# A change to a kernel

A Trainium2 kernel in raw Bass. Each change is traced through the code before it is run; then its result is given, and at the end why.

## The inputs

From the reference program:

~~~python
D_MODEL = 1024
BATCH = 1
SEQ = 256
DEPTH = 1
HEAD_DIM = 64
RWKV_HEADS = 6
RWKV_W = RWKV_HEADS * HEAD_DIM
D_DECAY_LORA = 64
D_AAA_LORA = 64
D_GATE_LORA = 128
RWKV_SPLITS = (RWKV_W, RWKV_W, RWKV_W, D_DECAY_LORA, D_AAA_LORA, D_GATE_LORA)
RWKV_COLS = sum(RWKV_SPLITS)
GN_EPS = 64e-5
NSA_Q_HEADS = 6
NSA_KV_GROUPS = 2
NSA_Q_PER_KV = NSA_Q_HEADS // NSA_KV_GROUPS
NSA_W = NSA_Q_HEADS * HEAD_DIM
NSA_KV_W = NSA_KV_GROUPS * HEAD_DIM
NSA_N_BRANCH = 3
NSA_SPLITS = (NSA_W,) + (NSA_KV_W,) * 6 + (NSA_Q_HEADS * NSA_N_BRANCH,)
NSA_COLS = sum(NSA_SPLITS)
CMP_LEN = 32
CMP_STRIDE = 16
CMP_HIDDEN = 128
SEL_LEN = 64
SEL_TOPK = 16
WINDOW = 512
Q_BLOCK = 64
FORCED_BONUS = 1e3
NEG_INF = -1e30
S5_GROUPS = 16
S5_CH = 16
S5_W = S5_GROUPS * S5_CH
S5_STATE = 64
DT_MIN = 0.001
DT_MAX = 0.1
D_MIX = RWKV_W + NSA_W + S5_W
N_IN = RWKV_COLS + NSA_COLS + S5_W
D_FF = 2816
CONV_W = 3
PLE_DIM = 256
NORM_EPS = 1e-6
DEPTH_2 = 2
N_POOL_LAYERS = DEPTH_2 // 2
ATTN_BLOCK = 128
def setup_inputs(seed=0):
    out = dict(first_inputs(seed))
    for name, value in second_inputs(seed + 1).items():
        if name != "x":
            out[name + "_2"] = value
    return out
def setup_inputs(seed=0):
    import zlib
    import numpy as np
    out = dict(_drawn_inputs(seed))
    spreads = {}
    factors = {'post_mix_norm': 3.738,
     'pre_ffn_norm': 3.498,
     'post_ffn_norm': 4.765,
     'rw_k_k': 7.73,
     'rw_k_a': 4.228,
     'rw_gn_w': 4.828,
     'rw_gn_b': 4.522,
     'cmp_pe_k': 64.0,
     'cmp_pe_v': 8.0,
     's5_lam_re': 64.0,
     's5_lam_im': 25.6,
     's5_log_dt': 26.544,
     's5_b_re': 36.896,
     's5_b_im': 35.752,
     's5_c_re': 36.808,
     's5_c_im': 36.28,
     'conv_b': 3.578,
     'ple_norm': 8.0,
     'ada_b_2': 3.27,
     'norm1_g_2': 7.089,
     'norm2_g_2': 4.892,
     'pool_scale_2': 3.654,
     'kv_norm_g_2': 8.0,
     'kv_ada_b_2': 8.0,
     'ffn_conv_b_2': 8.0}
    for name, (base, spread) in spreads.items():
        noise = np.random.default_rng([zlib.crc32(name.encode()), seed]).standard_normal(out[name].shape)
        drawn = base * np.exp(spread * noise) if base else spread * noise
        out[name] = __import__('jax').numpy.asarray(drawn.astype(out[name].dtype))
    for name, factor in factors.items():
        out[name] = (out[name] * factor).astype(out[name].dtype)
    return out
~~~

## The kernel

This version passes the check below. Parts that the changes do not touch are left out, as marked.

~~~python
import itertools
import math
from contextlib import ExitStack
import concourse.bass as bass
from concourse import mybir
F32 = mybir.dt.float32
F32R = mybir.dt.float32r
ALU = mybir.AluOpType
ACT = mybir.ActivationFunctionType
AX = mybir.AxisListType
P = 128
T = 256
D = 1024
KT = D // P
FF = 2816
FT = FF // P
# ... lines 17 to 50 left out
    def settle(self):
        for signal, value in self.open.values():
            self.eng.wait_ge(signal, value)
        self.open = {}
def two_block_kernel(nc, a, out):
    ctx = ExitStack()
    with ctx:
# ... lines 58 to 119 left out
            flat = arena[:, off:off + n]
            return flat if len(dims) == 1 else shaped(flat, *dims)
        def parts(name, off, *dims):
            assert off + math.prod(dims) <= ARENA
            return place(name, ARENA0 + off, F32R, *dims)
        banks = ctx.enter_context(nc.psum_tensor("banks", [P, BANKS, 512], F32))
        xtok = at(0, 2, D)
        stage = at(2048, 6, P)
        ptok = at(2816, 2, T)
        zs = at(0, RW_TILES, T)
        kcs = at(2816, 4, T)
        kd = at(3840, 4, T)
        qT = at(4864, 3, T)
        vtok = at(5632, 2, T)
        gate = at(6144, 2, 18)
        uT = at(6208, 2, T)
        lora_w = at(6720, 384)
        g2_w = at(7104, 384)
        cw2 = at(7488, 3, HD)
        M0 = 7680
        tabC, tabS = at(M0, 8, T), at(M0 + 2048, 8, T)
        BT = at(M0 + 4096, 2, 2, P)
        CT = at(M0 + 4608, 2, 2, P)
        wglu = at(M0 + 5120, 2, 512)
        s5w = at(M0 + 6144, 2, 5, 2, T)
        s5v = at(M0 + 11264, 24, 8)
        bfull = at(M0 + 11456, 2, 8, 16)
        bmul = at(M0 + 11712, 2, 8, 16)
        bdup = at(M0 + 11968, 2, 8, 2, 16)
        cdup = at(M0 + 12480, 2, 2, P)
        ygel = at(M0 + 12992, 2, T)
        s5g = at(M0 + 13504, 2, T)
        powr = at(M0 + 14016, 2, 8)
        ptmp = at(M0 + 14032, 2, 8, P)
        assert M0 + 16080 <= ARENA
        nsc = at(M0 + 17664, 2, 2, T)
        gate_rows = ygel[0:18, 0, :]
        npt = at(M0 + 18688, 2, 4, P)
        NB = M0 + 15312
        otok = at(M0 + 14480, 2, 384)
        chid = at(NB, P)
        hid = at(NB + 768, 2, 32)
        kcT = at(NB + 896, 2, NCMP)
        vbd = at(NB + 928, 2, 3, HD)
        csc = at(NB + 1312, 2, 6, 32)
        cst = at(NB + 1696, 2, 4, 6)
        nst = at(NB + 1744, 4, 4, 2)
        cpt = (at(M0 + 14032, 2, P), at(NB + P, 2, P))
        hidv = at(M0 + 14288, 2, 3, 32)
        W = [at(M0 + 768 * i, 3, T) for i in range(12)]
        TM = [[at(M0 + 768 * i, 2, 3, P) for i in range(6)] + [at(M0 + 15360 + 768 * i, 2, 3, P) for i in range(3)],
              [at(o, 2, 3, P) for o in (2816, 3584, 4352, 5664, 6432, M0 + 17664, M0 + 18432)] +
              [place("hn_a", HN, F32, 2, 3, P), place("hn_b", HN + KT * T, F32, 2, 3, P)]]
        KEEP = [[at(M0 + 12288 + 768 * i, 2, 3, P) for i in range(4)],
                [TM[0][4], TM[0][5], TM[1][7], at(768, 2, 3, P)]]
        tok4 = [at(M0 + 9216, 4, 3, P), at(5664, 4, 3, P)]
        AM = [at(M0 + 10752, 3, 2, P), place("am_1", HN + KT * T, F32, 3, 2, P)]
        AU = [at(M0 + 11520, 3, 2, P), at(1536, 3, 2, P)]
        EB, HB = at(M0, 4, 3, P), at(M0 + 1536, 4, 3, P)
        ST = at(2816, 7, 3, P)
        Pend = at(5632, 3, 8)
        assert M0 + 17664 <= ARENA
        HI0 = ARENA - HI_SLOTS * SLOT
# ... lines 183 to 188 stand in the diff
        assert 13312 + FT * T <= HI0
        ct = at(5632, 2, 2, T)
        eT = at(8192, KT, T)
        eb, sqb, yb = at(6656, KT, T), at(8704, KT, T), at(10752, KT, T)
        pu = at(10240, KT, T)
        pv = at(12288, 2, D)
        dk, dv, dq = at(0, 2, 6, T), at(3072, 2, 2, 3, T), at(6144, 2, 6, T)
        late_sums = at(0, 512)
        dsc = [shaped(late[:, 6 * T:9 * T], 2, 3 * P), at(9216, 2, 6 * P)]
        dpt = [(at(18808, 3, P), shaped(late[:, 9 * T:9 * T + 3 * P], 3, P)), (at(10752, 6, P), at(11520, 6, P))]
        attn = at(12288, KT, T)
        dst = at(14336, 4, 3, 2)
        hn2 = at(14400, KT, T)
        hn2_lo, hn2_hi = parts("hn2_lo", 14400, KT, T), parts("hn2_hi", 16448, KT, T)
        assert 18496 + 39 * KT <= 18808 and 18808 + 3 * P <= HI0
        late_pad = at(18496, KT, 39)
        outt = at(0, 2, D)
        dint = at(12288, 2, T)
        wide_sb = at(12800, T)
        def rows(x, pat, **k):
            return x.rearrange(pat, **k)
        vecs = [("pre_mix", rows(a["pre_mix_norm"], "l (j p) -> (l j) p", p=P)),
                ("post_mix", rows(a["post_mix_norm"], "l (j p) -> (l j) p", p=P)),
                ("pre_ffn", rows(a["pre_ffn_norm"], "l (j p) -> (l j) p", p=P)),
                ("post_ffn", rows(a["post_ffn_norm"], "l (j p) -> (l j) p", p=P)),
                ("ple_norm", rows(a["ple_norm"], "l (j p) -> (l j) p", p=P)),
                ("norm1", rows(a["norm1_g_2"], "l (j p) -> (l j) p", p=P)),
                ("norm2", rows(a["norm2_g_2"], "l (j p) -> (l j) p", p=P)),
                ("kv_norm", rows(a["kv_norm_g_2"], "(j p) -> j p", p=P)),
                ("final", rows(a["final_g_2"], "(j p) -> j p", p=P)),
                ("c", rows(a["c_2"], "l (j p) -> (l j) p", p=P)),
                ("pool_scale", rows(a["pool_scale_2"], "l (j p) -> (l j) p", p=P)),
                ("mu", rows(a["shift_mu"], "l (j p) -> (l j) p", p=P)),
                ("w0", rows(a["rw_w0"], "l (j p) -> (l j) p", p=P)),
                ("a0", rows(a["rw_a0"], "l (j p) -> (l j) p", p=P)),
                ("k_k", rows(a["rw_k_k"], "l (j p) -> (l j) p", p=P)),
                ("k_a", rows(a["rw_k_a"], "l (j p) -> (l j) p", p=P)),
                ("r_k", rows(a["rw_r_k"], "l (j p) -> (l j) p", p=P)),
                ("gn_w", rows(a["rw_gn_w"], "l (j p) -> (l j) p", p=P)),
                ("gn_b", rows(a["rw_gn_b"], "l (j p) -> (l j) p", p=P)),
                ("pe_k", rows(a["cmp_pe_k"], "l (j q) d -> (l j) (q d)", q=2)),
                ("pe_v", rows(a["cmp_pe_v"], "l (j q) d -> (l j) (q d)", q=2)),
                ("s5_d", rows(a["s5_d"], "l (j p) -> (l j) p", p=P)),
                ("lam_re", rows(a["s5_lam_re"], "l (j g) n -> (l j) (g n)", g=2)),
                ("lam_im", rows(a["s5_lam_im"], "l (j g) n -> (l j) (g n)", g=2)),
                ("ada_b", rows(a["ada_b_2"], "l (j p) -> (l j) p", p=P)),
                ("kv_ada_b", rows(a["kv_ada_b_2"], "(j p) -> j p", p=P)),
                ("conv_w", rows(a["conv_w"], "l w (j p) -> (l w j) p", p=P)),
                ("conv_b", rows(a["conv_b"], "l (j p) -> (l j) p", p=P)),
                ("fconv_w", rows(a["ffn_conv_w_2"], "l w (j p) -> (l w j) p", p=P)),
                ("fconv_b", rows(a["ffn_conv_b_2"], "l (j p) -> (l j) p", p=P))]
        row0, n = {}, 0
        for name, src in vecs:
            row0[name] = n
            n += src.shape[0]
        assert n <= 6 * P
        row0["log_dt"] = 6 * P
        def col(name, i=0):
            return par[:, row0[name] + i:row0[name] + i + 1]
        def cols(name, n, i=0):
            return par[:, row0[name] + i:row0[name] + i + n]
        omm, hw0, ha0, omka = (lambda i: drv[:, i:i + 1]), (lambda i: drv[:, 11 + i:12 + i]), \
            (lambda i: drv[:, 14 + i:15 + i]), (lambda i: drv[:, 17 + i:18 + i])
        eps_col, gn_eps_col = drv[:, 20:21], drv[:, 22:23]
        def mc(layer, which, i):
            j = 48 * layer + 8 * which + i
            return mod[:, j:j + 1]
# ... lines 256 to 292 left out
        for f in range(3):
# ... lines 294 to 297 left out
            for m in range(4):
                for i in range(3):
                    chunk_src["down", f, m, i] = k256(ffn_down[f], m, 8 * i, min(8 * i + 8, FT))
# ... lines 301 to 333 left out
        def given_back(job):
# ... lines 335 to 346 left out
            if job[0] == "uu" and job[1] > 0:
                return sem("act_split"), FT * job[1] + job[2] + 1
# ... lines 349 to 372 left out
        conv_base = [0, 2 * FT, 3 * FT]
# ... lines 374 to 384 left out
        def _(pe):
# ... lines 386 to 407 left out
                return bank
            def opened(job):
                bank = next_bank()
                numbered(job, bank)
                return banks[:, bank, :]
            def held_back():
                bank = next_bank()
                held.add(bank)
                return bank
            def gathered(i):
                numbered(("acc", i), held_back())
            begun = set()
            def in_turn(key):
                if key not in chunk_no:
                    slot = len(chunk_no) % SLOTS
                    chunk_no[key] = len(chunk_no)
                    landed_count[slot] += 16 * len(chunk_src[key])
                    chunk_landed[key] = (landed[slot], landed_count[slot])
                    if key in split:
                        split_no[key] = len(split_no)
            def chunk(key):
                if key not in begun:
                    in_turn(key)
                    begun.add(key)
                    if key == early[0]:
                        pe.wait_ge(sem("early_hi"), 1)
                    elif key in early:
                        pe.wait_ge(sem("early_lo"), early.index(key))
                    elif key in split:
                        pe.wait_ge(sem("lo_ready"), split_no[key] + 1)
                    else:
                        pe.wait_ge(*chunk_landed[key])
                used_at[key] = job_no[current[0]]
                chunk_used[key] = (psum_ready, used_at[key] + 1)
                if key in split or key in early:
                    k, n = KT if key in early else chunk_src[key][0].shape[1], 0
                    n = chunk_flat(key)[0].shape[1] // k
                    return [shaped(part, k, n) for part in chunk_flat(key)[1:]]
                return chunk_view(key)
            def copied(job):
                pe.wait_ge(*freed(job))
            def mm(o, l, r, start=True, stop=True, **k):
                return nc.tensor.matmul(o, l, r, start=start, stop=stop, **k)
            def close(ins, jobs=1):
                ins.then_inc(psum_ready, jobs)
            def turn(job, pieces):
                b, off = opened(job), 0
                for src in pieces:
                    n, m = src.shape[0], src.shape[1]
                    last = nc.tensor.transpose(b[0:m, off:off + n], src, ident[0:n, 0:n])
                    off += n
                close(last)
            def tile(job, key, c0, rhs, part=0, kts=KT, m=P, first=None, n=T):
                b = opened(job)
                w = chunk(key)[part]
                for k in range(kts):
                    if first:
                        first(k)
                    l = w[:, k, c0:c0 + m]
                    last = mm(b[0:m, 0:n], l, rhs[:, k, :], start=(k == 0), stop=(k == kts - 1))
                close(last)
            def three_passes(o, w, x, start, stop):
                (w_lo, w_hi), (x_lo, x_hi) = w, x
# ... lines 471 to 476 stand in the diff
                for k in range(KT):
                    last = three_passes(b[0:m, 0:T], [v[:, k, c0:c0 + m] for v in w], [v[:, k, :] for v in x],
                                        k == 0, k == KT - 1)
                close(last)
            def split_rows(job, outs, key, x):
                b = opened(job)
                w = chunk(key)
                for cols_, cut in outs:
                    for k in range(KT):
                        last = three_passes(b[:, cols_], [v[:, k, cut] for v in x], [v[:, k, :] for v in w],
                                            k == 0, k == KT - 1)
                close(last)
            def steadied(o, n):
                for _ in range(n):
                    mm(o[:, 0:T], steady[:, :], steady[:, :].unsqueeze(1).broadcast_to([P, 2, P]))
            def first_tiles(rnd, jobs, x, ks=tuple(range(KT)), ms=None, norm=None, idle=0):
                low, high = x
                todo = []
                if norm is not None:
                    b_ms = opened(("ms", norm[0]))
                for job, key, c0 in jobs:
                    b = opened(job)[:, 0:T]
                    todo.append((b, [v[:, :, c0:c0 + P] for v in chunk(key)]))
                steadied(todo[0][0], idle)
                for n, k in enumerate(ks):
                    pe.wait_ge(sem("x_high"), KT * (rnd + 1) + n + 1)
                    for b, (w_lo, w_hi) in todo:
                        mm(b, w_hi[:, k, :], high[:, k, :], start=(n == 0), stop=False)
                        mm(b, w_lo[:, k, :], high[:, k, :], start=False, stop=False)
                for t, (b, (_, w_hi)) in enumerate(todo):
                    for n, k in enumerate(ks):
                        if t == 0:
                            pe.wait_ge(sem("x_split"), KT * (rnd + 1) + n + 1)
                        if t == 0 and n == KT - 1 and norm is not None:
                            mean_square_of(norm[0], b_ms, norm[1], (0,))
                        if t == len(todo) - 1 and n == KT - 1 and ms is not None:
                            gathered(ms)
                        last = mm(b, w_hi[:, k, :], low[:, k, :], start=False, stop=(n == KT - 1))
                    close(last, 2 if ms is not None and t == len(todo) - 1 else 1)
            def mean_square_of(i, b, sq, ks):
                for k in ks:
                    if i == 2:
                        pe.wait_ge(sem("squares_summed"), 1)
                    elif i in SUMMED and k == 0:
                        copied(("acc", i))
                    elif i in SUMMED:
                        pe.wait_ge(sem("squares"), square_base[i] + k + 1)
                    elif k % 2 == 0 or k == KT - 1:
                        pe.wait_ge(sem("squares"), square_base[i] + (1, 1, 2, 2, 3, 3, 4, 5)[k])
                    for s in range(2):
                        last = mm(b[:, s:s + 1], sq[:, k, s * P:s * P + P], ones_mean[:, 0:1],
                                  start=(k == s == 0), stop=(k == KT - 1 or i == 2), skip_group_check=True)
                if ks[-1] == KT - 1 or i == 2:
                    close(last)
                    if i in SUMMED:
                        held.remove(bank_no["acc", i])
            def spread(i, scratch=True):
                for x in range(3 if scratch else 0):
                    opened(("xs", i, x))
                b = opened(("wd", i))
                if i in (3, 5, 6, 7, 8):
                    steadied(b, 5)
                pe.wait_ge(sem("rs_small"), NORM_ORDER.index(i) + 1)
# ... lines 540 to 551 left out
            def last_tile(job, key, x, ms):
# ... lines 553 to 557 left out
                for k in range(KT):
                    last = three_passes(b[:, 0:T], [v[:, k, 128:256] for v in w], [v[:, k, :] for v in x],
# ... lines 560 to 569 left out
            def ada(n=1):
                for _ in range(n):
                    if ada_left:
# ... lines 573 to 582 left out
                        for k in range(KT):
# ... lines 584 to 588 left out
                            last = mm(banks[q:q + 32, ADA_BANK, :], x, w[:, k % 4, :],
                                      start=(first and k < 4), stop=(final and k >= 4), tile_position=(0, q),
                                      skip_group_check=True)
# ... lines 592 to 620 left out
            for k in range(KT):
                pe.wait_ge(sem("x_high"), k + 1)
                for b, (_, w_hi) in todo:
                    mm(b, w_hi[:, k, :], hn_hi[:, k, :], start=(k == 0), stop=False)
            for k in range(KT):
                pe.wait_ge(sem("x_split"), k + 1)
                for b, (_, w_hi) in todo:
                    mm(b, w_hi[:, k, :], hn_lo[:, k, :], start=False, stop=False)
            pe.wait_ge(sem("first_lo"), 1)
            for b, (w_lo, _) in todo:
                for k in range(KT):
                    last = mm(b, w_lo[:, k, :], hn_hi[:, k, :], start=False, stop=(k == KT - 1))
# ... lines 633 to 703 left out
            def compressed_scores():
# ... lines 705 to 707 left out
                for s in range(2):
                    halves = [opened(("cs", s, x)) for x in range(2)]
                    for i in range(3):
                        for x, b in enumerate(halves):
# ... lines 712 to 818 left out
            def gram(name, s):
                lw, rw = {"N": (7, 6), "L": (6, 7), "MT": (8, 6), "Rb": (7, 9), "Rk": (8, 9)}[name]
                cut = slice(s * P, s * P + P)
                halves = [(opened((name, s, p)), slice(64 * p, 64 * p + 64)) for p in range(2)]
                for c in range(3):
                    for b, q in halves:
# ... lines 825 to 900 left out
            def outputs(s):
# ... lines 902 to 904 left out
                for c in range(3):
                    for p in range(2):
                        last = mm(b[64 * p:64 * p + 64, c * P:c * P + P], AU[s][:, c, 1, p * HD:p * HD + HD],
                                  KEEP[s][1][:, p, c, :], start=(c == 0), stop=False, skip_group_check=True)
                for c in range(3):
                    for p in range(2):
                        last = mm(b[64 * p:64 * p + 64, c * P:c * P + P], tok4[s][:, 3, c, p * HD:p * HD + HD],
                                  KEEP[s][2][:, p, c, :], start=False, stop=False, skip_group_check=True)
                copied(("st", 3 if s == 0 else 6))
                copied(("rt", s))
                for q in range(max(1, 4 * s), 4 * s + 4):
                    for c in range(3):
                        o = c * P + 32 * (q % 4)
                        last = mm(b[:, o:o + 32], ST[:, q - 1, c, :], W[9][:, c, 32 * q:32 * q + 32],
                                  start=False, stop=(q == 4 * s + 3), skip_group_check=True)
# ... lines 920 to 983 left out
                copied(("oT", c))
            pe.wait_ge(sem("gn_rec"), 1)
            for c, b in enumerate(gw_banks):
                for s in range(2):
                    for p in range(2):
                        last = mm(b[p * HD:p * HD + HD, s * P:s * P + P],
                                  gn_small[:, 1, c, s, p:p + 1].broadcast_to([P, HD]), ident[:, :])
                close(last)
            def spread_kept(i):
                kept = [held_back() for _ in range(4)]
                for x in range(3):
                    numbered(("xs", i, x), kept[x])
                numbered(("wd", i), kept[3])
                pe.wait_ge(sem("rs_small"), NORM_ORDER.index(i) + 1)
                for s in range(2):
                    last = mm(banks[:, kept[3], s * P:s * P + P], rs_of(i)[:, 2 + s:3 + s].broadcast_to([P, P]), ident[:, :])
                close(last, 4)
                return kept
            projection(0, "out", "out", (hn_lo, hn_hi), (1, sqb), (3, 4, 5, 6, 7, 0, 1, 2))
            ple(2)
            kept = spread_kept(1)
            down_used = [0]
            def last_turn(s, k):
                pe.wait_ge(sem("h_gained"), k + 1)
                o = P * (k % 4)
                return nc.tensor.transpose(last_banks[s, k // 4][:, o:o + P], h_last[:, k, s * P:s * P + P], ident[:, :])
            last_banks = {}
            def ffn(f, first, ms):
                tiles = [((nm, f, 2 * i + x), (nm, f, i), 128 * x) for i in range(FT // 2) for nm in ("ug", "uu")
                         for x in range(2)]
                begin = 4 if f else 3
                first_tiles(first, tiles[:begin], (hn_lo, hn_hi), norm=None if f else (2, sqb), idle=8 if f else 0)
                if f == 0:
                    for bank in kept:
                        held.remove(bank)
                    turn_of[0] = kept[0]
                    spread(2, False)
                    ada_columns()
                for t in tiles[begin:]:
                    split_tile(*t, (hn_lo, hn_hi))
                for m in range(4):
                    if f == 0 and m == 2:
                        b = opened(("ms", 4))
                        pe.wait_ge(sem("eb_sum"), 1)
                        for s in range(2):
                            last = mm(b[:, s:s + 1], hn[:, 0, s * P:s * P + P], ones_mean[:, 0:1], start=(s == 0),
                                      skip_group_check=True)
                        close(last)
                    if f == 0 and m == 3:
                        spread(4, False)
                    if m == 0:
                        gathered(ms[0])
                    outs = [opened(("down", f, 2 * m + i)) for i in range(2)]
                    if m == 3:
                        current_job = current[0]
                        b_ms = opened(("ms", ms[0]))
                        current[0] = current_job
                    for c in range(3):
                        key = ("down", f, m, c)
                        w = chunk(key)
                        n = chunk_src[key][0].shape[1]
                        for i in range(2):
                            for k in range(n):
# ... lines 1047 to 1054 stand in the diff
                            current_job = current[0]
                            for x in range(2):
                                for s in range(2):
                                    last_banks[s, x] = opened(("fin", s, x))
                            current[0] = current_job
                            for k in (0, 1, 2, 4, 5):
                                for s in range(2):
                                    last_turn(s, k)
                        if c < 2:
                            last.then_inc(sem("down_used"), 1)
                            down_used[0] += 1
                            chunk_used[key] = (sem("down_used"), down_used[0])
                            used_at[key] = job_no["down", f, 2 * m] - 0.5
                if f < 2:
                    mean_square_of(ms[0], b_ms, ms[1], (0, 6, 7))
                    spread(ms[0])
                else:
                    mean_square_of(ms[0], b_ms, ms[1], (0, 6))
                    for s in range(2):
                        last_turn(s, 6)
                    mean_square_of(ms[0], b_ms, ms[1], (7,))
                    for k in (3, 7):
                        for s in range(2):
                            close(last_turn(s, k))
            ple(3)
            pe.wait_ge(sem("steady_ready"), 1)
            ffn(0, 1, (3, sqb))
            projection(2, "pg", "pleg", (hn_lo, hn_hi), (5, sqb), idle=13)
            def grouped(gq):
                for i in range(2):
                    copied(("pi", 2 * gq + i))
                for s in range(2):
                    b = opened(("pv", gq, s))
                    w = chunk(("pgrp", 0))[0]
                    for k in range(2):
                        t = 2 * gq + k
                        last = mm(b[:, 0:T], pu[:, t, s * P:s * P + P], w[:, t, :], start=(k == 0), stop=(k == 1))
                    close(last)
            def pooled(gq):
                for m in (2 * gq, 2 * gq + 1):
                    b = opened(("pp", m))
                    if m == 6:
                        steadied(b, 12)
                    if m == 2 * gq:
                        for s in range(2):
                            copied(("pv", gq, s))
                    mm(b[:, 0:BAND0], pv[:, 0, m * P:m * P + P], bands[:, gq, 0:BAND0], stop=False, skip_group_check=True)
                    close(mm(b[:, P:T], pv[:, 1, m * P:m * P + P], bands[:, gq, BAND0:BAND0 + P], start=False,
                             skip_group_check=True))
            tiles = [(("pi", m), ("pin", m // 2), 128 * (m % 2)) for m in range(8)]
            first_tiles(3, tiles[:4], (hn_lo, hn_hi), idle=9)
            split_tile(*tiles[4], (hn_lo, hn_hi))
            pe.wait_ge(sem("bands_ready"), 1)
            grouped(0)
            split_tile(*tiles[5], (hn_lo, hn_hi))
            grouped(1)
            pooled(0)
            split_tile(*tiles[6], (hn_lo, hn_hi))
            pooled(1)
            grouped(2)
            split_tile(*tiles[7], (hn_lo, hn_hi))
            pooled(2)
            grouped(3)
# ... lines 1118 to 1126 left out
            def values(c, br, s):
                b = opened(("dv", c, br, s))
                w = chunk(("kv", 12 + 4 * br + c))
                for k in range(KT):
                    last = three_passes(b[:, 0:T], [v[:, k, s * P:s * P + P] for v in (hn_lo, hn_hi)],
# ... lines 1132 to 1170 left out
            def dil_values(i):
# ... lines 1172 to 1181 left out
                for kt in range(s + 1):
                    for br in range(3):
                        for x in range(2):
                            col_ = HD * (2 * (hp % 2) + x)
                            last = mm(b[64 * x:64 * x + 64, 0:P], dv[:, c % 2, kt, br, col_:col_ + HD],
                                      dpt[s][x][:, 3 * kt + br, :], start=(kt == br == 0), stop=(kt == s and br == 2),
                                      skip_group_check=True)
                pe.wait_ge(sem("dil_rec"), i + 1)
                for x in range(2):
                    last = mm(b[64 * x:64 * x + 64, P:2 * P], dst[:, i % 4, 2, x:x + 1].broadcast_to([P, HD]), ident[:, :],
                              skip_group_check=True)
# ... lines 1193 to 1206 left out
            def out_passes(m, bank, ks):
                w = chunk(("do", m // 2))
                cut = slice(128 * (m % 2), 128 * (m % 2) + 128)
                for k in ks:
                    last = three_passes(banks[:, bank, 0:T], [v[:, k, cut] for v in w], (hn_lo[:, k, :], hn_hi[:, k, :]),
# ... lines 1212 to 1303 left out
        def _(pool):
# ... lines 1305 to 1336 left out
            raw, low, high = chunk_flat(early[0])
            pool.wait_ge(sem("early_hi"), 1)
            led.emit(g.tensor_tensor(low, raw, high.bitcast(F32), ALU.subtract), sem("first_lo"))
# ... lines 1340 to 1421 left out
            def low_parts(keys):
                for key in keys:
                    raw, low, high = chunk_flat(key)
                    pool.wait_ge(sem("hi_ready"), split_no[key] + 1)
                    led.emit(g.tensor_tensor(low, raw, high.bitcast(F32), ALU.subtract), sem("lo_ready"))
# ... lines 1427 to 1457 left out
        def _(dve):
# ... lines 1459 to 1463 left out
            def modulation_before(job):
                while ada_jobs and job_no[ada_jobs[0]] < job_no[job]:
# ... lines 1466 to 1473 left out
                    if aj[1]:
                        settle()
                        l, sc = 1, 4
                        stt(gsc[:, 32:40], mod[:, 48 * l + 8 * sc:48 * l + 8 * sc + 8], 1.0, cols("norm2", 8, 8), ADD, MUL,
# ... lines 1478 to 1490 left out
            def stt(o, x, s, y, op0, op1, signal=None, value=None):
                led.emit(v.scalar_tensor_tensor(out=o, in0=x, scalar=s, in1=y, op0=op0, op1=op1), signal, value)
# ... lines 1493 to 1497 left out
            def low_part(n, low, x, high):
                dve.wait_ge(sem("x_high"), KT + n + 1)
                tt(low, x, high.bitcast(F32), SUB, sem("x_split"))
# ... lines 1501 to 1523 left out
            def scaled_parts(i, gain, rnd, high, low, signal, shift=None, slots=None):
                wide, x = slots or norm_scale(i)
                n = len(x)
                for step in range(KT + n - 1):
                    if step < KT:
# ... lines 1529 to 1531 left out
                        stt(x[k % n], h[:, k, :], gain(k), wide, MUL, MUL, signal)
                    if step >= n - 1:
# ... lines 1534 to 1536 left out
                        if shift is None:
                            tt(low[:, k, :], y, high[:, k, :].bitcast(F32), SUB, sem("x_split"))
                        else:
                            stt(low[:, k, :], y, mod[:, shift + k:shift + k + 1], high[:, k, :].bitcast(F32), ADD, SUB,
# ... lines 1541 to 1547 left out
            def early_low(c):
                raw, low, high = chunk_flat(early[c])
                dve.wait_ge(sem("early_hi"), c + 1)
                tt(low, raw, high.bitcast(F32), SUB, sem("early_lo"))
# ... lines 1552 to 1575 left out
            stt(cond[:, :], cond[:, :], 1.0, cols("c", 8), ADD, MUL)
# ... lines 1577 to 1589 left out
            stt(z(5), z(4), -6.28125, z(3), MUL, ADD)
            settle()
            stt(z(5), z(4), -(2 * math.pi - 6.28125), z(5), MUL, ADD)
# ... lines 1593 to 1597 left out
            stt(z(6), z(5), math.pi / 2, z(6), ADD, ADD)
# ... lines 1599 to 1623 left out
            for i in range(RW_TILES):
                b = take(("rw", i))
                dve.wait_ge(sem("shift_own"), i + 1)
                stt(zs[:, i, 1:T], b[:, 0:T - 1], col("mu", i), zs[:, i, 1:T], MUL, ADD, *freed(("rw", i)))
# ... lines 1628 to 1676 left out
            def s5_y(j):
                b, q = take(("y5", j)), slice(32 * (j % 4), 32 * (j % 4) + 32)
                f = j // 4
                stt(ygel[q, f, :], uT[q, f, :], par[q, row0["s5_d"] + f:row0["s5_d"] + f + 1], b[q, 0:T], MUL, ADD,
                    *freed(("y5", j)))
            slopes6 = nsa_slopes(6)
            def nsa_bias(i):
# ... lines 1684 to 1688 left out
                stt(nsc[:, u, :, 0:nk], dist[:, s, 0:nk].unsqueeze(1).broadcast_to([P, 2, nk]), -slopes6[hh],
# ... lines 1690 to 1693 left out
            def nsa_out(i):
# ... lines 1695 to 1702 left out
                stt(o, b[:, 0:HD], nst[:, i % 4, 3, 0:1], o, MUL, ADD)
                settle()
                stt(o, b[:, HD:2 * HD], nst[:, i % 4, 3, 1:2], o, MUL, ADD, *freed(("nv", i)))
# ... lines 1706 to 1726 left out
            for j in range(8):
# ... lines 1728 to 1741 left out
                elif j == 4:
# ... lines 1743 to 1749 left out
                    for s in range(2):
                        stt(cst[:, s, 3, :], cst[:, s, 2, :], row_ok[:, s:s + 1], gate[:, s, 0::3], MUL, MUL)
# ... lines 1752 to 1762 left out
            for i in range(3, 12):
# ... lines 1764 to 1804 left out
                elif i == 9:
# ... lines 1806 to 1812 left out
                    for c in range(3):
                        stt(W[5][:, c, :], rr[:, c, :], col("r_k", c), kk_[:, c, :], MUL, MUL,
                            sem("bonus_in") if c == 2 else None)
                    tt(W[7], W[4], W[3], MUL)
                    stt(W[6].rearrange("p a b -> p (a b)"), W[4].rearrange("p a b -> p (a b)"), -1.0,
# ... lines 1818 to 1873 left out
            def block(q):
                s, r = q // 4, q % 4
                b = three(take(("H", s, r)))
                for c in range(3):
                    o = ST[:, 0, c, :] if q == 0 else HB[:, r, c, :]
                    stt(o, b[:, c, :], Pend[:, c, q:q + 1], head_ones[:, :], MUL, MUL,
# ... lines 1880 to 1890 left out
            def state(q):
                b = three(take(("st", q)))
                for c in range(3):
                    stt(ST[:, q, c, :], b[:, c, :], Pend[:, c, q:q + 1], HB[:, q % 4, c, :], MUL, ADD,
# ... lines 1895 to 1921 left out
            for c in range(3):
                stt(gw[c], zs[:, c, :], col("gn_w", c), gw[c], MUL, MUL)
            settle()
            for c in range(3):
                stt(gw[c], gw[c], col("gn_b", c), W[11][:, c, :], ADD, ADD)
# ... lines 1927 to 1931 left out
            def add_normed_split(i, gain, y, rnd, high, low, next_gain=None):
                wide, x = norm_scale(i)
                scaled = []
                for k in range(KT + 2):
                    if k < KT:
                        if k >= 3:
                            dve.wait_ge(sem("x_split"), KT * (rnd + 1) + k - 2)
                        stt(x[k % 3], y[:, k, :], col(gain, k), wide, MUL, MUL)
                        scaled.append(led.count["dve_own"])
                    if 1 <= k <= KT:
                        own_done(scaled[k - 1])
                        tt(x[(k - 1) % 3], h[:, k - 1, :], x[(k - 1) % 3], ADD, sem("h_ready"))
                    if k >= 2:
                        dve.wait_ge(sem("h_copied"), KT * (rnd - 1) + k - 1)
                        if next_gain is None:
                            tt(low[:, k - 2, :], x[(k - 2) % 3], high[:, k - 2, :].bitcast(F32), SUB, sem("x_split"))
                        else:
                            stt(low[:, k - 2, :], x[(k - 2) % 3], col(next_gain, k - 2), high[:, k - 2, :].bitcast(F32),
                                MUL, SUB, sem("x_split"))
            def ffn(f):
                W0, B0, n = (row0["conv_w"], row0["conv_b"], 44) if f == 0 else \
                    (row0["fconv_w"] + 66 * (f - 1), row0["fconv_b"] + 22 * (f - 1), 22)
                def in_psum(j):
                    return bank_of(("ug", f, j))[:, T:2 * T] if f == 0 else bank_of(("uu", f, j))[:, 0:T]
                def product(j):
                    u = j % 2
                    dve.wait_ge(sem("gate_act"), FT * f + j + 1)
                    if f:
                        take(("uu", f, j))
                    else:
                        placed(("uu", f, j))
                    other, y = ct[:, u, 1 if f == 0 else 0, :], in_psum(j)
                    tt(act_hi[:, j, :], other, y, MUL)
                    tt(y, other, y, MUL, sem("act_ready"))
                def act_low(j):
                    dve.wait_ge(sem("act_ready"), FT * f + j + 1)
                    tt(act_lo[:, j, :], in_psum(j), act_hi[:, j, :].bitcast(F32), SUB, sem("act_split"))
                def convolved(x, j, between=None):
                    nm = ("ug", "uu")[x]
                    b = take((nm, f, j))
                    if f == 0:
                        tt(b[:, 0:T], b[:, 0:T], wide_sb, MUL, sem("normed"))
                        if between is not None:
                            act_low(between)
                    dve.wait_ge(sem("conv_own"), conv_base[f] + (4 * (j // 2) + 2 * x + j % 2 if f == 0 else j) + 1)
                    t = ct[:, j % 2, x, :]
                    w = W0 + 22 * x + j
                    stt(t[:, 1:T], b[:, 0:T - 1], par[:, w + n:w + n + 1], t[:, 1:T], MUL, ADD)
                    first_tap = led.count["dve_own"]
                    if f and between is not None:
                        act_low(between)
                    dve.wait_ge(sem("dve_own"), first_tap)
                    stt(t[:, 2:T], b[:, 0:T - 2], par[:, w:w + 1], t[:, 2:T], MUL, ADD,
                        *((sem("conv_done"),) if f == 0 and x == 0 else freed((nm, f, j))))
                if f == 0:
                    dve.wait_ge(*freed(("wd", 2)))
                for j in range(0, FT, 2):
                    convolved(0, j, j - 1 if j else None)
                    convolved(0, j + 1)
                    if f == 0:
                        convolved(1, j)
                    product(j)
                    if f == 0:
                        convolved(1, j + 1, j)
                    else:
                        act_low(j)
                    product(j + 1)
                    if f == j == 0:
                        modulation_before(("uu", 0, 2))
                act_low(FT - 1)
# ... lines 2002 to 2007 stand in the diff
            def modulated(i, n, rnd, low, high, shift, **k):
                return scaled_parts(i, lambda k: gsc[:, 8 * n + k:8 * n + k + 1], rnd, high, low, sem("x_scaled"), shift, **k)
            for k in range(1, 6):
                add_square(1, k, sqb)
            add_normed_split(1, "post_mix", yb, 1, hn_hi, hn_lo, "pre_ffn")
            placed(("ms", 2))
            rec(rs_of(2)[:, 2:4], rs_of(2)[:, 0:2], sem("rs_small"))
            ffn(0)
            dve.wait_ge(sem("eb_squares"), 4)
            for n in (4, 2, 1):
                tt(hn[:, 0:n, :], hn[:, 0:n, :], hn[:, n:2 * n, :], ADD, sem("eb_sum") if n == 1 else None)
                settle()
            dve.wait_ge(sem("late_consts"), 1)
            for br, low in ((1, 3), (2, 15)):
                m = bdist[:, br, :, :]
                led.emit(v.tensor_scalar(m.bitcast(mybir.dt.int32), dint.bitcast(mybir.dt.int32), low, None,
                                         ALU.bitwise_and))
            settle()
            for br in (1, 2):
                m = bdist[:, br, :, :]
                ts(m, m.bitcast(mybir.dt.int32), 1.0, ALU.min, FAR, MUL)
            settle()
            for br in (1, 2):
                tt(bdist[:, br, :, :], bdist[:, br, :, :], dist[:, :, :], ALU.max)
            wide, _ = norm_scale(4)
            for k in range(KT):
                stt(eb[:, k, :], eb[:, k, :], col("ple_norm", k), wide, MUL, MUL, sem("eb_scaled"))
            for k in range(1, 6):
                add_square(3, k, sqb)
            add_normed_split(3, "post_ffn", yb, 2, hn_hi, hn_lo)
            dve.wait_ge(sem("h_copied"), 2 * KT)
            settle()
            gated = []
            for m in range(KT + 1):
                if m < KT:
                    dve.wait_ge(sem("pg_act"), m + 1)
                    g = bank_of(("pg", m))[:, 0:T]
                    stt(g, g, 1.0, eb[:, m, :], ADD, MUL)
                    gated.append((g, led.count["dve_own"]))
                if m:
                    g, n = gated[m - 1]
                    own_done(n)
                    stt(h[:, m - 1, :], g, 0.5, h[:, m - 1, :], MUL, ADD, sem("h_ready"))
                if m >= 4:
                    add_square(5, m - 3, sqb)
            dve.wait_ge(sem("gains"), 4)
            modulated(5, 0, 3, hn_lo, hn_hi, 0)
            def grouped(gq):
                b = take(("pv", gq, 1))
                copy(pv[:, 1, gq * T:gq * T + T], b[:, 0:T], *freed(("pv", gq, 1)))
            def pooled(m):
                dve.wait_ge(sem("pp_scaled"), m + 1)
                low_part(32 + m, eT_lo[:, m, :], bank_of(("pp", m))[:, T:2 * T], eT_hi[:, m, :])
            grouped(0)
            grouped(1)
            for m in range(4):
                pooled(m)
            grouped(2)
            pooled(4)
            pooled(5)
            grouped(3)
            pooled(6)
            pooled(7)
            for m in range(8):
                b = take(("po", m))
                stt(h[:, m, :], b[:, 0:T], mc(0, 2, m), h[:, m, :], MUL, ADD, *freed(("po", m)))
# ... lines 2074 to 2083 left out
            def dil_bias(i):
# ... lines 2085 to 2088 left out
                for job, brs in (("da", (0, 1)), ("db", (2,))) if s else (("da", (0, 1, 2)),):
                    for x in range(2):
                        b = take((job, i, x))
                        for n, br in enumerate(brs):
                            stt(dsc[s][:, x, br * nk:br * nk + nk], bdist[:, br, s, 0:nk],
# ... lines 2094 to 2131 left out
            for m in range(8):
                b = take(("dw", m))
                stt(h[:, m, :], b[:, 0:T], mc(1, 2, m), h[:, m, :], MUL, ADD, *freed(("dw", m)))
# ... lines 2135 to 2148 left out
        def _(act_):
# ... lines 2150 to 2162 left out
            def reach(job, limit=99):
                sums_before(job)
                while high_done[0] < len(split_order) and limit:
# ... lines 2166 to 2181 left out
                    raw, _, high = chunk_flat(key)
                    af(high, raw, ACT.Identity, sem("hi_ready"))
# ... lines 2184 to 2208 left out
            def high_parts(i, n, high, bias=lambda k: None, slots=None):
                x = slots or norm_slots(i)
                for k in range(KT):
                    act_.wait_ge(sem("x_scaled"), KT * n + k + 1)
                    high_part(high[:, k, :], x[k % len(x)], **({} if bias(k) is None else {"bias": bias(k)}))
# ... lines 2214 to 2221 left out
            def early_high(c):
# ... lines 2223 to 2225 left out
                raw, _, high = chunk_flat(early[c])
                af(high, raw, ACT.Identity, sem("early_hi"))
# ... lines 2228 to 2404 left out
            def modulate(i, n, high, sh, slots=None):
                high_parts(i, n, high, lambda k: mod[:, sh + k:sh + k + 1], slots)
            def ffn(f):
                W0, B0, n = (row0["conv_w"], row0["conv_b"], 44) if f == 0 else \
                    (row0["fconv_w"] + 66 * (f - 1), row0["fconv_b"] + 22 * (f - 1), 22)
                def own(x, j):
# ... lines 2411 to 2417 left out
                    if j >= 2:
                        act_.wait_ge(sem("act_ready" if x or f else "gate_act"), FT * f + j - 1)
# ... lines 2420 to 2432 left out
                for j in range(0, FT, 2):
# ... lines 2434 to 2458 left out
            act_.wait_ge(psum_ready, job_no["uu", 0, FT - 1] + 1)
# ... lines 2460 to 2621 left out
~~~

## The check

Each version is built for the chip and then run in the instruction-level simulator with its race detector on. The run must end, and the outputs must be finite and agree with the reference within bounds. A version can fail by a data race, a semaphore race, a deadlock, NaN or inf, wrong values, a read of memory that it has not written, or a refusal by the build. The simulator fills memory that was never written with NaN and refuses most reads of bytes that still belong to an earlier tile. The race detector takes semaphore waits and drains, with what follows from them, as order. Queue order serves between TensorE's matmuls and transposes, except in the row-tile case below; on another engine it does not order a compute instruction's write after an earlier compute instruction's read, whatever the distance. It also counts as data races, when nothing orders them, two engines on one PSUM bank and 32-partition quadrant, reads included; two matmuls from different row tiles of one tiling mode into one bank and quadrant; and two Pool instructions in which different Q7 cores both read or both write the same 16 partitions, the cores being counted from each operand's start partition. A wait on an engine's compute instruction covers its earlier compute instructions. Most reads of SBUF or PSUM bytes last written under another tensor's name are refused, padding included.

## Change 1, to the kernel above

~~~diff
--- before.py
+++ after.py
@@ -183,6 +183,7 @@
         ring_hi = parts("ring_hi", HI0, HI_SLOTS, SLOT)
         act = at(0, FT, T)
         act_lo, act_hi = parts("act_lo", 0, FT, T), parts("act_hi", 13312, FT, T)
+        act_pair = parts("act_pair", 0, 2, 13312)[:, :, 0:FT * T].rearrange("p a (t n) -> p a t n", n=T)
         early_pair = parts("early_hi", M0 + 6144, 2, SLOT)
         early_hi = [early_pair[:, 0, :], early_pair[:, 1, :], parts("early_third", M0 + 17664, 1, SLOT)[:, 0, :]]
         eT_lo, eT_hi = parts("eT_lo", 8192, KT, T), parts("eT_hi", 0, KT, T)
@@ -471,6 +472,10 @@
                 mm(o, w_hi, x_hi, start=start, stop=False)
                 mm(o, w_hi, x_lo, start=False, stop=False)
                 return mm(o, w_lo, x_hi, start=False, stop=stop)
+            def two_passes(b, w, pair, high, start, stop):
+                w_lo, w_hi = w
+                mm(b, w_hi, pair, start=start, stop=False, skip_group_check=True)
+                return mm(b[:, T:2 * T], w_lo, high, start=False, stop=stop, skip_group_check=True)
             def split_tile(job, key, c0, x, m=P):
                 b = opened(job)
                 w = chunk(key)
@@ -1047,8 +1052,13 @@
                                 t = 8 * c + k
                                 if m == 0 and i == 0:
                                     pe.wait_ge(sem("act_split"), FT * f + t + 1)
-                                last = three_passes(outs[i][:, 0:T], [v[:, k, i * P:i * P + P] for v in w],
-                                                    (act_lo[:, t, :], act_hi[:, t, :]), t == 0, t == FT - 1)
+                                halves = [v[:, k, i * P:i * P + P] for v in w]
+                                if f and 2 * m + i < 7:
+                                    last = two_passes(outs[i], halves, act_pair[:, :, t, :], act_hi[:, t, :],
+                                                      t == 0, t == FT - 1)
+                                else:
+                                    last = three_passes(outs[i][:, 0:T], halves, (act_lo[:, t, :], act_hi[:, t, :]),
+                                                        t == 0, t == FT - 1)
                             if c == 2:
                                 close(last, 2 if m == i == 0 else 1)
                         if f == 2 and (m, c) == (3, 1):
@@ -2002,6 +2012,9 @@
                 if f:
                     for m in range(8):
                         b = take(("down", f, m))
+                        if m < 7:
+                            stt(h[:, m, :], b[:, T:2 * T], mc(f - 1, 5, m), h[:, m, :], MUL, ADD)
+                            settle()
                         stt(h[:, m, :], b[:, 0:T], mc(f - 1, 5, m), h[:, m, :], MUL, ADD, *freed(("down", f, m)))
                         if 2 <= m <= 6:
                             add_square(7 if f == 1 else 9, m - 1, hn)
~~~

### Trace

1. The diff, in order.
- Hunk 1 adds `act_pair = parts("act_pair", 0, 2, 13312)`, cut to `0:FT * T` and viewed as `p a t n`. It touches arena elements 0 to 26623.
- Hunk 2 adds `two_passes`. It issues two matmuls: one over 512 moving columns into `b`, one over 256 columns into `b[:, T:2 * T]`.
- Hunk 3 uses `two_passes` for the down tiles with `f` of 1 or 2 and `2 * m + i < 7`. Tile 7 and all of `f == 0` keep `three_passes`. No signal changes.
- Hunk 4 adds, for `m < 7`, a DVE `stt` from `b[:, T:2 * T]` into `h[:, m, :]`, then `settle()`, ahead of the old `stt` that gives the bank back.

2. Does the new placement fit? `parts` asserts `off + math.prod(dims) <= ARENA`, and here 2 * 13312 = 26624. The value of `ARENA` is on a left-out line. `npt = at(M0 + 18688, 2, 4, P)` already occupies up to 7680 + 18688 + 1024 = 27392 in the passing kernel. It is an arena slice, so the arena has at least 27392 elements. The assertion holds.

3. Does the view address the two parts? Half a = 0 starts at element 0, where `act_lo` starts. Half a = 1 starts at 13312, where `act_hi` starts. FT * T = 22 * 256 = 5632, so the cut keeps 0..5631 and 13312..18943. For t = 0 the pair reads 0..255 and 13312..13567; for t = 11 it starts at 2816 and 16128; for t = 21 it ends at 5631 and 18943. The addresses are those of `act_lo[:, t, :]` and `act_hi[:, t, :]`. The elements between, which other data may hold, are not read.

4. Is the wide matmul legal? `act_pair[:, :, t, :]` is [128, 2, 256], partitions from dim 0 and 512 moving columns, in F32R. The weight is one of the two `chunk(key)` parts cut to 128 columns. The Trainium skill's TensorE page allows a 128×512 moving operand, and its PSUM page allows one 2 KiB bank of output. `opened` returns `banks[:, bank, :]`, exactly 512 fp32. The out access is [128, 512] against moving [128, 2, 256]; `steadied` passes a two-dim moving operand into a flat 256-column output in the same way. This closes.

5. Are the accumulation bits right? At t = 0 the first matmul has `start=True` and covers all 512 columns. The next one, on columns 256..511, has `start=False` and adds to what was just written there. At t = 1 to 21 everything adds. The only `stop=True` is at t = 21, on the upper half. The PSUM page says `last_mm` has no observable effect, and `skip_group_check=True` is given on both. The sums are low half w_hi·x_lo, upper half w_hi·x_hi + w_lo·x_hi: together the three old products. Nothing is lost or doubled.

6. Does the 256..511 half collide with another use of the bank? `outs` holds two freshly opened banks, one per tile. `b_ms` is opened separately at m = 3, and `last_banks` are opened as further jobs. On the PE side no printed line writes a down bank's upper half meanwhile. The `close(last, 2 if m == i == 0 else 1)` still rides on the tile's last matmul, and the skill states that matmuls complete in program order.

7. The DVE side. For m = 0, `take(("down", f, 0))` precedes both reads. The new `stt` computes h += upper * mc, with no job signal, so `led.emit` uses its default. `settle()` then waits before the second `stt` reads `h[:, 0, :]`. That satisfies the need for a wait on a same-engine read after write. The second adds the lower half and emits `*freed(("down", f, m))`; a wait on it also covers the earlier read of the bank. Each `stt` has one PSUM tensor, one SBUF tensor and a pointer scalar. For m = 6 the pattern is the same; for m = 7 only `b[:, 0:T]` is read, matching `three_passes`. `add_square` for m = 2..6 takes index m - 1, finished a round before. The values would be right.

8. Is the pair ready when read? The waits `pe.wait_ge(sem("act_split"), FT * f + t + 1)` stand before the matmuls for m = 0, i = 0. With f = 1: t = 0 waits for 23, t = 11 for 34, t = 21 for 44. `act_low(j)` increments it after writing `act_lo`, and it waits on `act_ready`, which `product` raises after `act_hi`. Both parts have landed by then, so there is no race by address.

9. Who wrote those bytes, under which name? The old reads are of `act_lo[:, t, :]` and `act_hi[:, t, :]`. The writers are `tt(act_hi[:, j, :], other, y, MUL)` in `product` and `tt(act_lo[:, j, :], in_psum(j), ..., sem("act_split"))` in `act_low`. The names come from `parts("act_lo", 0, FT, T)` and `parts("act_hi", 13312, FT, T)`, each passing its own name to `place(name, ARENA0 + off, F32R, *dims)`. The new read goes through `parts("act_pair", ...)`, a third name. No printed line writes through `act_pair`.

10. Could `place` hand back a view of one shared tensor, so that names do not matter? Its body is left out. What is printed points to separate tensors: it takes an absolute offset, a dtype and a name, whereas `at` slices `arena` and takes none. `early_pair = parts("early_hi", M0 + 6144, 2, SLOT)` is instead one placement from which both `early_hi` entries are sliced, so writer and reader share a name. `act_pair` is not built so: `act_lo` and `act_hi` remain their own placements. The check refuses most reads of bytes last written under another tensor's name, and bytes 0..255 of either half were last written as `act_lo` and `act_hi`.

11. When is this met? `f` is 0 in the first feed-forward, where the condition `if f and ...` is false. The first `two_passes` is at f = 1, m = 0, c = 0, k = 0, i = 0, with operand `act_pair[:, :, 0, :]`. The read occurs on every schedule, before any output depends on it.

12. Weighing. Capacity, addresses, matmul width, accumulation bits, semaphores and the two-step add into `h` all close. The one fault is the name: the moving operand of the first wide matmul in `ffn(1)` reads bytes last written through `act_lo` and `act_hi` under the name `act_pair`. The forecast is a refused read of memory that counts as another tensor's data. The remaining doubt is only the unseen body of `place`.

Verdict before the run: it reads memory that it has not written, or goes out of bounds (chance of passing: 12 in 100).

### Result

The version read memory that it had not written, or went out of bounds.

~~~text
RuntimeError: Attempt to read data for sbuf tensor act_pair (id: 59) accessed memory that's potentially conflicting with
  - act_lo (line 108, 
~~~

## Trying a fix

Steps 9 and 11 found it. The message, cut after its first entry, names `act_pair` as the reader and `act_lo` as the conflicting owner. The repair must give writers and readers one name; slicing both parts from `act_pair` serves every printed use at once.

~~~diff
--- before.py
+++ after.py
@@ -183,6 +183,6 @@
         ring_hi = parts("ring_hi", HI0, HI_SLOTS, SLOT)
         act = at(0, FT, T)
-        act_lo, act_hi = parts("act_lo", 0, FT, T), parts("act_hi", 13312, FT, T)
         act_pair = parts("act_pair", 0, 2, 13312)[:, :, 0:FT * T].rearrange("p a (t n) -> p a t n", n=T)
+        act_lo, act_hi = act_pair[:, 0, :, :], act_pair[:, 1, :, :]
         early_pair = parts("early_hi", M0 + 6144, 2, SLOT)
         early_hi = [early_pair[:, 0, :], early_pair[:, 1, :], parts("early_third", M0 + 17664, 1, SLOT)[:, 0, :]]
~~~

Both parts keep their addresses, 0 to 5631 and 13312 to 18943, so waits and values stay as traced, while `product`, `act_low` and both kinds of pass now use the name `act_pair`. The placement spans a gap that arena data occupies, but no access names the gap's bytes. A check that took the outer range of the wide read would still refuse it, and a left-out use might need the old whole tensors. Both seem less likely than a pass. Chance of passing: 83 in 100.

The patched version passed the check.

The run confirms that the one-name patch passes the simulator's check, wide view over the gap included; the patched version was not run on a chip. The patch only quiets the check: addresses, waits and instructions are the same as before. It gives up no overlap and no part of the change, and the printed code shows no other place to mend.

## Why change 1 failed

The deciding rule is the stated check: most reads of bytes last written under another tensor's name are refused, and this matmul's was one. Before the change, `three_passes` read the parts through `act_lo` and `act_hi`, the names that `act_low` and `product` write, so no read crossed names. There was no wrong byte to cure.

On a chip the operand is an address and a pattern, the two halves start at the same elements, and `pe.wait_ge(sem("act_split"), FT * f + t + 1)` orders the read after both writes. By the code only the checker objects; a chip run is not run.

The trace in hindsight. The forecast was right, and by the right cause. Step 9 decided it, and step 11 placed the first such read in `ffn(1)`. One detail of step 10 is wrong, without weight for the verdict: it says that both `early_hi` entries are sliced from `early_pair`, but the list has three, and the third is its own placement, `early_third`. Recounted: 22 * 256 = 5632, 13312 + 5632 = 18944, and `FT * f + t + 1` gives 23, 34 and 44 for t = 0, 11 and 21. Step 10 rested on the left-out body of `place` and inferred separate tensors from its arguments; the message settles that with its own tensor name and id. Step 2's bound on the arena, and the sums in steps 5 and 7, fit the pass of the patched version in the simulator.

To carry over. When a change reads bytes through another named placement, of whatever width, check that the last write of those bytes went through that same placement; equal addresses and correct waits do not satisfy this checker's name rule.
